# Transformer layer with causal attention, gated convolution and gated feed-forward network

A Trainium2 kernel in Tile, and a series of changes to it. Each change is traced through the code, then its result is given.

The kernel runs one layer on 256 tokens of width 1024, with the fp32 matmul operands split into a high and a low F32R part and their products formed as three TensorE matmuls into PSUM. Packed weights arrive in chunks of up to 2048 columns; ScalarE writes nearly all of the units' high parts and VectorE their low parts into tiles of 11 slots per tag. `slot` issues one unit's products, then the ScalarE and VectorE work registered for that unit, with steps that `on` takes from `STEPS` mapped to a unit and a part of its slot. Attention probabilities of pair `p` pass through `PT`, a region of the tile `vpt`, as a high part from `probs_h` and a low part from `probs_l`. Tile derives the semaphores from the order in which the code accesses each tile, and hands out pool slots at first writes.

## The inputs

The reference program's inputs, by name, type and shape:

~~~text
x: float32 [1, 256, 1024]
positions: int32 [1, 256]
w_in: float32 [1, 1024, 5120]
b_gate: float32 [1, 2048]
w_attn_out: float32 [1, 512, 1024]
conv_w_mix: float32 [1, 3, 512]
w_conv_out: float32 [1, 512, 1024]
w_o: float32 [1, 1024, 1024]
ln1_g: float32 [1, 1024]
ln1_b: float32 [1, 1024]
w_up: float32 [1, 1024, 5632]
conv_w_ffn: float32 [1, 3, 5632]
w_down: float32 [1, 2816, 1024]
ln2_g: float32 [1, 1024]
ln2_b: float32 [1, 1024]
~~~

## The kernel

This version passes the check below. Parts that the changes do not touch are left out, as marked.

~~~python
import math
from contextlib import ExitStack
import concourse.bass as bass
import concourse.tile as tile
from concourse import mybir
from concourse._compat import with_exitstack
F32 = mybir.dt.float32
F32R = mybir.dt.float32r
BF16 = mybir.dt.bfloat16
I32 = mybir.dt.int32
U16 = mybir.dt.uint16
AF = mybir.ActivationFunctionType
ALU = mybir.AluOpType
P = 128
S = 256
D = 1024
KT = D // P
H = 8
HD = 64
AW = 512
CW = 512
DFF = 2816
NP = DFF // P
ALPHA = 2.0 ** 0.25
EPS = 1e-5
SCALE = 1.0 / math.sqrt(HD)
NEG = -1e30
INV_FREQ = [1.0, 0.1939227432012558, 0.03760603070259094, 0.007292664609849453,
            0.0014142135623842478, 0.00027424818836152554, 5.318295734468848e-05,
            1.0313385246263351e-05]
TWO_PI = 6.283185307179586
PI_LO = 3.1415925
MAGIC = 12582912.0
def two_pi_parts(n, bits):
    parts, rest = [], TWO_PI
    for _ in range(n):
        e = math.floor(math.log2(rest))
        q = 2.0 ** (e - bits + 1)
        c = math.floor(rest / q) * q
        parts.append(c)
        rest -= c
    parts.append(rest)
    return parts
CHUNK = 2048
PIECES = {0: (0, 512, 768, 1280, 1792), 1: (0, 768, 1792), **{c: (0, 1024, 2048) for c in range(36, 41)}}
OFF_B, OFF_C, OFF_H, OFF_G = 3 * AW, 3 * AW + CW, 3 * AW + 2 * CW, 3 * AW + 3 * CW
TAIL = 8
LAST = 4
DOWNS = {3: 2, 4: 1, 5: 2, 6: 2, 7: 1, 8: 2, 9: 2, 10: 2}
def ffn_order():
    out, d = [], 0
    for c in range(NP // 2):
        out.extend(("up", c, v) for v in range(4))
        for _ in range(DOWNS.get(c, 0)):
            out.append(("dn", d, 0))
            d += 1
    out.extend(("dn", i, 0) for i in range(d, NP))
    assert d == NP - TAIL
    return out
def plan():
    chunks, units, first = [], [], {}
    def chunk(*us):
        c, off = len(chunks), 0
        chunks.append([])
        for k, n, blocks in us:
            chunks[c].append(len(units))
            units.append((c, off, k, n, blocks))
            off += k * n
        assert off <= CHUNK
    def mark(name):
        first[name] = len(units)
    def rows(w, k):
        chunk(*[(1, D, [(w, k + u, k + u + 1, 0, D)]) for u in range(2)])
# ... lines 74 to 108 left out
def transfers(chunks, units):
    out, at = [], 0
    for c, us in enumerate(chunks):
# ... lines 112 to 115 left out
        for a, b in zip(cuts, cuts[1:]):
            out[c].append((a, b, at))
            at += P * (b - a)
    return out
@with_exitstack
def layer_kernel(ctx: ExitStack, tc: tile.TileContext, x, wpack, cpack, b_gate, ln1_g, ln1_b, ln2_g, ln2_b, out):
    nc = tc.nc
    cst = ctx.enter_context(tc.tile_pool(name="cst", bufs=1))
    big = ctx.enter_context(tc.tile_pool(name="big", bufs=1))
    wp = ctx.enter_context(tc.tile_pool(name="wp", bufs=1))
    tmp = ctx.enter_context(tc.tile_pool(name="tmp", bufs=1))
    psum = ctx.enter_context(tc.tile_pool(name="psum", bufs=4, space=bass.MemoryType.PSUM))
    single = ExitStack()
    ps_pool = single.enter_context(tc.tile_pool(name="qk", bufs=2, space=bass.MemoryType.PSUM))
    ctx.enter_context(tc.manual_schedule())
    def acc_bank(name):
        return psum.tile([P, 512], F32, tag="acc", name=name)
    def ps_bank(name):
        return ps_pool.tile([P, 512], F32, tag="ps", name=name)
    def scratch(shape, name, bufs=None, tag="scr"):
        return tmp.tile(shape, F32, tag=tag, name=name, bufs=bufs or 5)
    halves = None
    xr = None
    RAW_BUFS, HL_BUFS = 4, 11
    RAW_HOMES = {4: "d8", 5: "e8", 6: "rows", 7: "x"}
    EARLY = RAW_BUFS + len(RAW_HOMES)
# ... lines 142 to 146 left out
    def issue_dma(c):
        c = min([c] + hold)
        while len(raws) <= c and len(raws) < len(chunks):
            i = len(raws)
            if i in RAW_HOMES:
                t = big.tile([P, CHUNK], F32, tag=RAW_HOMES[i], name=f"raw{i}")
            else:
                t = wp.tile([P, CHUNK], F32, tag="raw", name=f"raw{i}", bufs=RAW_BUFS)
            raws.append(t)
            for j, (a, b, off) in enumerate(blocks[i]):
                queue = nc.scalar if i == 0 and j % 2 else nc.sync
                queue.dma_start(t[:, a:b], wpack[off:off + P * (b - a)].rearrange("(p n) -> p n", p=P))
    def issue_ready():
        while len(raws) < len(chunks) and all(units[u]["l"] is not None for u in chunks[len(raws) - RAW_BUFS]):
            n = len(raws)
            issue_dma(n)
            if len(raws) == n:
                return
    def load_xr():
        nonlocal xr
        xr = big.tile([P, 2, D], F32, tag="x", name="xr")
        nc.sync.dma_start(xr, x[0].rearrange("(t p) d -> p t d", p=P))
    LAST_UNITS = [U["dn", i] for i in range(NP - LAST, NP)]
    negmean = cst.tile([P, LAST], F32, name="negmean")
    def alloc(u, part, tag):
        k, n = units[u]["shape"]
        units[u][part] = wp.tile([P, k, n], F32R, tag=tag, name=f"{tag}{u}", bufs=HL_BUFS)
    def split_start(u):
        issue_dma(units[u]["chunk"] + RAW_BUFS - 1)
        alloc(u, "h", "wh")
        alloc(u, "l", "wl")
        return units[u]["h"], units[u]["l"]
    def split_h(u):
        issue_dma(units[u]["chunk"] + RAW_BUFS - 1)
        alloc(u, "h", "wh")
        if u in LAST_UNITS:
            j = LAST_UNITS.index(u)
            nc.scalar.activation(units[u]["h"], raw_of(u), AF.Identity, bias=negmean[:, j:j + 1])
        else:
            nc.scalar.activation(units[u]["h"], raw_of(u), AF.Copy)
        if u + MEAN_AHEAD in LAST_UNITS:
            row_mean(u + MEAN_AHEAD)
    MEAN_AHEAD = 3
    def row_mean(u):
        j = LAST_UNITS.index(u)
        raw = raw_of(u)[:, 0]
        nc.scalar.activation(raw, raw, AF.Copy, accum_out=negmean[:, j:j + 1])
        nc.gpsimd.tensor_scalar(negmean[:, j:j + 1], negmean[:, j:j + 1], -1.0 / D, None, op0=ALU.mult)
    def split_l(u):
        alloc(u, "l", "wl")
        if u in LAST_UNITS:
            j = LAST_UNITS.index(u)
            nc.vector.scalar_tensor_tensor(units[u]["l"], raw_of(u), negmean[:, j:j + 1], units[u]["h"].bitcast(F32),
                                           op0=ALU.add, op1=ALU.subtract)
        else:
            nc.vector.tensor_tensor(units[u]["l"], raw_of(u), units[u]["h"].bitcast(F32), op=ALU.subtract)
    def raw_of(u):
        un = units[u]
        k, n = un["shape"]
        return raws[un["chunk"]][:, un["off"]:un["off"] + k * n].rearrange("p (k n) -> p k n", k=k)
    def split_part(u, k0, k1, eng=None):
        un = units[u]
        hl_split(un["h"][:, k0:k1], un["l"][:, k0:k1], raw_of(u)[:, k0:k1], eng)
    def split(u, eng=None):
        if u < len(units) and units[u]["h"] is None:
            split_start(u)
            split_part(u, 0, units[u]["shape"][0], eng)
        elif u < len(units) and units[u]["l"] is None:
            split_l(u)
    def low(l, src, h):
        nc.vector.tensor_tensor(l, src, h.bitcast(F32), op=ALU.subtract)
    def hl_split(h, l, src, eng=None):
        nc.scalar.activation(h, src, AF.Copy)
        (eng or nc.vector).tensor_tensor(l, src, h.bitcast(F32), op=ALU.subtract)
    issue_dma(1)
    warm = acc_bank("warm")
    def warm_up(n):
        some = nc.const_aps.tensor(1.0, (P, P), BF16)
        for i in range(n):
            nc.tensor.matmul(warm[:, 0:P], some, some, start=True, stop=True)
    warm_up(31)
    mask = scratch([P, 512], "mask", tag="fc", bufs=2)
    for c in range(3):
        nc.gpsimd.memset(mask[:, c * P:(c + 1) * P], 0.0)
    nc.gpsimd.affine_select(out=mask[:, 256:384], in_=mask[:, 256:384], compare_op=ALU.is_ge, fill=NEG, base=0,
                            pattern=[[-1, P]], channel_multiplier=1)
    nc.gpsimd.affine_select(out=mask[:, 0:128], in_=mask[:, 0:128], compare_op=ALU.is_ge, fill=NEG, base=0,
                            pattern=[[-1, P]], channel_multiplier=1)
    MASK = [mask[:, 0:128], mask[:, 128:384]]
    PCOL = [slice(0, 128), slice(128, 384)]
    neghalf = cst.tile([P, 1], F32, name="neghalf")
    nc.gpsimd.memset(neghalf, -0.5)
    neghalf2 = cst.tile([P, 1], F32, name="neghalf2")
    invf = cst.tile([P, 8], F32, name="invf")
    for i, f in enumerate(INV_FREQ):
        nc.gpsimd.memset(invf[:, i:i + 1], f)
    consts = cst.tile([P, 146 + 2 * KT], F32, name="consts")
    nc.sync.dma_start(consts, cpack)
    posi = consts[:, 144:146].bitcast(I32)
    LN1G, LN1B = (consts[:, 146 + i * KT:146 + (i + 1) * KT] for i in range(2))
    xT = big.tile([P, KT, 2, S], F32R, tag="xT", name="xT")
    xh, xl = xT[:, :, 0], xT[:, :, 1]
    def w_ffn(tap, j):
        return consts[:, tap * 44 + j:tap * 44 + j + 1]
    def w_mix(tap, j):
        return consts[:, 132 + tap * 4 + j:133 + tap * 4 + j]
    cs = cst.tile([P, 2, 2, 8], F32, name="cs")
    RT = {}
    def rope_tables(part):
# ... lines 256 to 259 left out
        if part == 1:
            n, r = RT["n"], RT["r"]
            for c in parts[1:]:
                nc.vector.scalar_tensor_tensor(r, n, -c, r, op0=ALU.mult, op1=ALU.add)
            nc.vector.tensor_scalar(r[:, 0], r[:, 0], math.pi / 2, None, op0=ALU.add)
            nc.vector.tensor_scalar(r, r, PI_LO, -PI_LO, op0=ALU.min, op1=ALU.max)
# ... lines 266 to 270 left out
        nc.vector.tensor_tensor(ang, posf[:, :, None].to_broadcast([P, 2, 8]),
                                invf[:, None, :].to_broadcast([P, 2, 8]), op=ALU.mult)
        n = RT["n"] = temps[:, 18:50].rearrange("p (f t i) -> p f t i", f=2, t=2)
        r = RT["r"] = temps[:, 50:82].rearrange("p (f t i) -> p f t i", f=2, t=2)
        for f, ph in ((0, 0.25), (1, 0.0)):
            nc.vector.tensor_scalar(n[:, f], ang, 1.0 / TWO_PI, ph, op0=ALU.mult, op1=ALU.add)
        nc.vector.tensor_scalar(n, n, MAGIC, MAGIC, op0=ALU.add, op1=ALU.subtract)
        for f in range(2):
            nc.vector.scalar_tensor_tensor(r[:, f], n[:, f], -parts[0], ang, op0=ALU.mult, op1=ALU.add)
    def mm3(o, ah, al, bh, bl, start, stop):
        nc.tensor.matmul(o, ah, bh, start=start, stop=False)
        nc.tensor.matmul(o, ah, bl, start=False, stop=False)
        nc.tensor.matmul(o, al, bh, start=False, stop=stop)
    def unit_rows(u, k0, banks, ah, al, first, last, ts=(0, 1)):
        un = units[u]
        nk = un["shape"][0]
        for t in ts:
            for k in range(nk):
                mm3(banks[t], ah[:, k0 + k, t * P:(t + 1) * P], al[:, k0 + k, t * P:(t + 1) * P],
                    un["h"][:, k, :], un["l"][:, k, :], first and k == 0, last and k == nk - 1)
    LA = 4
    MIXW = (0, 0, 0, 0)
    MIXS = (10, 10, 8, 11)
    YH = (5, 6, 7, 8, 8, 9, 10, 10, 11, 11, 12, 13, 13, 14, 14, 15, 16, 17, 17, 18, 18, 18, 18, 18)
    YL = (4, 5, 6, 7, 8, 8, 9, 10, 10, 11, 11, 11, 12, 13, 13, 14, 14, 16, 17, 17, 18, 18, 18, 18)
    QK = [ps_pool.tile([P, 2, AW], F32, tag="qk", name=f"qk{t}") for t in range(2)]
    qkH = qkHT = None
    qkT = big.tile([P, 2, 2, KT, P], F32R, tag="b16", name="qkT")
    vpt = big.tile([P, 3584], F32R, tag="c16", name="vpt")
    vp = vpt[:, 0:2048].rearrange("p (t g n) -> p t g n", t=2, g=4)
    PT = vpt[:, 2048:3584].rearrange("p (a j n) -> p a j n", a=2, j=2)
    aT = yT = None
    def qk_plain(t, m):
        nonlocal qkH
        if qkH is None:
            qkH = big.tile([P, 2, 2, 2 * AW], U16, tag="rows", name="qkH")
# ... lines 307 to 321 left out
    def qk_transpose(t):
        nonlocal qkHT
        if qkHT is None:
            qkHT = big.tile([P, 2, 16, P], U16, tag="x", name="qkHT")
        nc.sync.dma_start_transpose(qkHT[:, t], qkH[:, t].rearrange("p w n -> p (w n)"))
    QW = {}
# ... lines 328 to 335 left out
    def qk_part(a, e, t):
        return qkT[:, a, t].rearrange("p (m g) q -> p m (g q)", m=2)[:, :, e * 256:(e + 1) * 256]
    def qk_h(e, t):
        nc.scalar.activation(qk_part(0, e, t), QW[e, t], AF.Copy)
    def qk_l(e, t):
        low(qk_part(1, e, t), QW[e, t], qk_part(0, e, t))
    SB, SM, PR = {}, {}, {}
# ... lines 343 to 355 left out
    def masked(p):
        st = tmp.tile([P, 16], F32, tag="st", name=f"st{p}", bufs=4)
        if p == 2:
            SM["late"] = big.tile([P, 2, 2, 384], F32, tag="rows", name="sm23")
# ... lines 360 to 386 left out
    def words(p):
        return PR[p][0].rearrange("p j n -> p (j n)").bitcast(U16).rearrange("p (n h) -> p h n", h=2)
    def probs_halves(p):
        nonlocal halves
        if p == 0:
            halves = big.tile([P, 2, 1536], U16, tag="x", name="halves")
        nc.vector.tensor_copy(halves[:, 0].rearrange("p (h n) -> p h n", h=2), words(p))
    def probs_T(p):
        nc.sync.dma_start_transpose(halves[:, 1].rearrange("p (m q) -> p m q", q=P), halves[:, 0])
# ... lines 396 to 401 left out
    def probs_h(p):
        nc.scalar.activation(PT[:, 0], PR[p][0], AF.Copy)
    def probs_l(p):
        low(PT[:, 1], PR[p][0], PT[:, 0])
    def attend(p):
# ... lines 407 to 411 left out
    def attend_out(p):
        PR[p, "c"] = [scratch([P, 2, S], f"ac{p}_{j}") for j in range(2)]
        for j in range(2):
            nc.scalar.activation(PR[p, "c"][j][0:HD], PR[p, "o"][j][HD:P], AF.Copy)
    def attend_sum(p):
        c, o = PR[p, "c"], PR[p, "o"]
        for j in range(2):
            nc.vector.tensor_tensor(c[0][j * HD:(j + 1) * HD], o[j][0:HD], c[j][0:HD], op=ALU.add)
        nc.vector.tensor_tensor(c[0][:, 0], c[0][:, 0], c[0][:, 1], op=ALU.add)
    def attend_h(p):
        nonlocal aT
        if aT is None:
            aT = big.tile([P, 4, 2, S], F32R, tag="d8", name="aT")
        nc.scalar.activation(aT[:, p, 0, :], PR[p, "c"][0][:, 0], AF.Copy)
    def attend_l(p):
        low(aT[:, p, 1, :], PR[p, "c"][0][:, 0], aT[:, p, 0, :])
    beside = {}
    def at(u, part, f, *a):
        beside.setdefault(u, {}).setdefault(part, []).append((f, a))
    def at_once(u, part, f, *a):
        beside.setdefault(u, {}).setdefault(part, []).insert(0, (f, a))
    done = {"h": 0, "l": 0}
    SPLIT_LAST = U[("up", 0)] + 2
    def slot(u, products=None):
        if products:
            products()
        mine = beside.pop(u, {})
        for f, a in mine.get("pe", []) + mine.get("act", []):
            f(*a)
        ahead = AHEAD[u - C0] if 0 <= u - C0 < len(AHEAD) else (LA + 1, LA)
        while done["h"] <= min(u + ahead[0], SPLIT_LAST):
            if units[done["h"]]["h"] is None:
                split_h(done["h"])
            done["h"] += 1
        for f, a in mine.get("act2", []) + mine.get("first", []):
            f(*a)
        while done["l"] <= min(u + ahead[1], SPLIT_LAST):
            if units[done["l"]]["l"] is None:
                split_l(done["l"])
            done["l"] += 1
        for f, a in mine.get("dve", []):
            f(*a)
    def v_parts(t):
        o = vp[:, t].rearrange("p g (a d) -> p g a d", d=HD)
        return o[:, :, 0:4:2], o[:, :, 1:4:2], banks[2][t].rearrange("p (g j d) -> p g j d", g=4, j=2)
    def evac_v():
        for t in range(2):
            h, _, b = v_parts(t)
            nc.scalar.activation(h, b, AF.Copy)
    def v_low(t):
        h, l, b = v_parts(t)
        low(l, b, h)
    def open_ps():
        nonlocal ps_pool
        single.close()
        ps_pool = single.enter_context(tc.tile_pool(name="ps", bufs=4, space=bass.MemoryType.PSUM))
    C0 = U[OFF_H]
    EARLY_SPLITS = C0 + 6
    STEPS = dict(vl=[3, 0],
             qw=[5, 7, 9, 13],
             qwE=[1, 1, 1, 0],
             qh=[7, 9, 11, 14],
             ql=[6, 9, 12, 16],
             s=[5, 11],
             m=[13, 17, 23, 24],
             e=[15, 21, 24, 31],
             n=[17, 23, 33, 37],
             w=[23, 25, 37, 43],
             wE=[0, 1, 0, 0],
             h=[24, 30, 38, 44],
             l=[25, 36, 39, 45],
             av=[13, 19, 22, 24],
             out=[26, 38, 44, 49],
             sum=[35, 42, 48, 51],
             ah=[41, 47, 50, 54],
             al=[44, 52, 53, 55],
             c1=[21, 35],
             c2a=[23, 26, 38, 41],
             c2d=[25, 29, 41, 44],
             c3=[35, 49],
# ... lines 492 to 504 left out
    AHEAD = list(zip(STEPS["lah"], STEPS["lal"]))
    def on(engine, step, f, *a):
        u, part = divmod(step, 2)
        at(C0 + u, (("act", "act2"), ("first", "dve"))[engine][part], f, *a)
    for t in range(2):
        at(C0, "first", rope, t)
        at(C0, "first", qk_transpose, t)
    for t in range(2):
        on(1, STEPS["vl"][t], v_low, t)
    at(C0 + 2, "first", open_ps)
    for i in range(4):
        on(STEPS["qwE"][i], STEPS["qw"][i], qk_words, i // 2, i % 2)
        on(0, STEPS["qh"][i], qk_h, i // 2, i % 2)
        on(1, STEPS["ql"][i], qk_l, i // 2, i % 2)
    for g in range(2):
        at(C0 + STEPS["s"][g], "pe", scores, (2 * g, 2 * g + 1))
    for p in range(4):
        on(1, STEPS["m"][p], masked, p)
        on(0, STEPS["e"][p], exps, p)
        on(1, STEPS["n"][p], normalize, p)
        on(1, STEPS["n"][p], probs_halves, p)
        on(1, STEPS["n"][p], probs_T, p)
        on(STEPS["wE"][p], STEPS["w"][p], probs_words, p)
        on(0, STEPS["h"][p], probs_h, p)
        on(1, STEPS["l"][p], probs_l, p)
        at(C0 + STEPS["av"][p], "pe", attend, p)
        on(0, STEPS["out"][p], attend_out, p)
        on(1, STEPS["sum"][p], attend_sum, p)
        on(0, STEPS["ah"][p], attend_h, p)
        on(1, STEPS["al"][p], attend_l, p)
    def x_split(k):
        issue_dma(max(k + RAW_BUFS - 1, min(k, RAW_BUFS) + EARLY - 1))
        if k == 1:
            nc.vector.tensor_copy(xh[:, k, :], raws[k][:, 0:S])
            low(xl[:, k, :], raws[k][:, 0:S], xh[:, k, :])
        else:
            hl_split(xh[:, k, :], xl[:, k, :], raws[k][:, 0:S])
    def qkv_split(k):
        if k < KT:
# ... lines 544 to 551 left out
    def qkv_weights(k, m):
        ua, ub = (units[U["qkv"] + 3 * k + 1 + e] for e in range(2))
        return (ub["h"][:, 0, :], ub["l"][:, 0, :]) if m == 2 else (ua["h"][:, m, :], ua["l"][:, m, :])
# ... lines 555 to 561 left out
    def low_last(k, m):
        for p in (0, 2, 1):
            qkv_passes(k, m, (0, 1), (p,))
    w0, wh0, wl0 = (a[:, 0] for a in (raw_of(1), *split_start(1)))
    def first_q(c, ps):
        cc = slice(c * 256, c * 256 + 256)
        for p in ps:
            for t in range(2):
                nc.tensor.matmul(banks[0][t][:, cc], (xl if p == 2 else xh)[:, 0, t * P:(t + 1) * P],
                                 (wl0 if p == 1 else wh0)[:, cc], start=c == 0 and p == 0, stop=False)
    issue_dma(EARLY - 1)
    nc.scalar.activation(xh[:, 0, :], raws[0][:, 0:S], AF.Copy)
    nc.vector.tensor_copy(wh0[:, 0:256], w0[:, 0:256])
    nc.vector.tensor_tensor(xl[:, 0, :], raws[0][:, 0:S], xh[:, 0, :].bitcast(F32), op=ALU.subtract)
    first_q(0, (0,))
    nc.scalar.activation(wh0[:, 256:512], w0[:, 256:512], AF.Copy)
    first_q(1, (0,))
    for c in range(2):
        first_q(c, (2,))
    for c in range(2):
        cc = slice(c * 256, c * 256 + 256)
        low(wl0[:, cc], w0[:, cc], wh0[:, cc])
        first_q(c, (1,))
    w1, h1, l1 = (a[:, 1] for a in (raw_of(1), units[1]["h"], units[1]["l"]))
    nc.scalar.activation(h1[:, 0:256], w1[:, 0:256], AF.Copy)
    nc.vector.tensor_copy(h1[:, 256:512], w1[:, 256:512])
    low(l1, w1, h1)
    low_last(0, 1)
    w2, h2, l2 = (a[:, 0] for a in (raw_of(2), *split_start(2)))
    nc.scalar.activation(h2[:, 0:256], w2[:, 0:256], AF.Copy)
    nc.vector.tensor_copy(h2[:, 256:512], w2[:, 256:512])
    low(l2, w2, h2)
    low_last(0, 2)
    qkv_split(1)
    qkv_split(2)
    for k in range(1, KT):
        for m in range(3):
            if KT - 3 <= k < KT - 1 and m < 2:
                split(C0 + 2 * (k - KT + 3) + m)
            if k == 1:
                low_last(k, m)
            elif k < KT - 1:
                qkv_passes(k, m, (0, 1), (0, 1, 2))
            elif m < 2:
                if m == 0:
                    for u in range(C0 + 4, EARLY_SPLITS):
                        split(u)
                qkv_passes(k, m, (0, 1), (0, 1, 2))
# ... lines 610 to 618 left out
    CB = {}
    z16 = big.tile([P, 4096], U16, tag="e8", name="z16")
    b16 = big.tile([P, 4096], U16, tag="d8", name="b16")
    def planes(a):
        return a.rearrange("p (w n) -> p w n", w=2)
    def h_copy(t):
        CB["z", t] = scratch([P, 512], f"cz{t}")
        nc.scalar.activation(CB["z", t], CB["h"][t], AF.Copy)
    def z_mul(t):
        nc.vector.tensor_tensor(CB["z", t], CB["c"][t], CB["z", t], op=ALU.mult)
    def z_halves(t):
        dst, src = planes(z16[:, t * 1024:(t + 1) * 1024]), CB["z", t].bitcast(U16).rearrange("p (n w) -> p w n", w=2)
        if STEPS["zhE"][t]:
            nc.vector.tensor_copy(dst, src)
        else:
            nc.scalar.activation(dst, src, AF.Copy)
    def turn(t, a):
        nc.sync.dma_start_transpose(a[:, 2048:].rearrange("p (m t q) -> p m t q", t=2, q=P)[:, :, t], a[:, t * 1024:(t + 1) * 1024])
    def turned(a, pr):
        return planes(a[:, 2048:])[:, :, pr * 512:(pr + 1) * 512].rearrange("p w (e s) -> p w e s", e=2)
    def join(eng, dst, src):
        if eng:
            nc.vector.tensor_copy(dst, src)
        else:
            nc.scalar.activation(dst.rearrange("p w e s -> p e s w"), src.rearrange("p w e s -> p e s w"), AF.Copy)
    def conv1(pr):
        z = CB["z", "T", pr] = scratch([P, 2, S + 2], f"z{pr}", tag="z", bufs=1)
        nc.vector.memset(z[:, :, 0:2], 0.0)
        dst = z.rearrange("p e s -> p (e s)").bitcast(U16).rearrange("p (e s w) -> p w e s", e=2, w=2)[:, :, :, 2:S + 2]
        join(STEPS["c1E"][pr], dst, turned(z16, pr))
    def b_halves(t):
        nc.scalar.activation(planes(b16[:, t * 1024:(t + 1) * 1024]), CB["b"][t].bitcast(U16).rearrange("p (n w) -> p w n", w=2), AF.Copy)
        turn(t, b16)
    def b_words(pr):
        CB["b", pr] = scratch([P, 2, S], f"cb{pr}")
        dst = CB["b", pr].rearrange("p e s -> p (e s)").bitcast(U16).rearrange("p (e s w) -> p w e s", e=2, w=2)
        join(STEPS["bjE"][pr], dst, turned(b16, pr))
    def conv2_act(pr, e):
        if e == 0:
            CB["t", pr] = scratch([P, 2, S], f"ct{pr}")
        nc.scalar.activation(CB["t", pr][:, e], CB["z", "T", pr][:, e, 2:S + 2], AF.Copy, scale=w_mix(2, 2 * pr + e))
    def conv2_dve(pr, e):
        z, t = CB["z", "T", pr], CB["t", pr]
        for tap in (1, 0):
            nc.vector.scalar_tensor_tensor(t[:, e], z[:, e, tap:S + tap], w_mix(tap, 2 * pr + e), t[:, e],
                                           op0=ALU.mult, op1=ALU.add)
    def conv3(pr):
        t = CB["t", pr]
        nc.vector.tensor_tensor(t, CB["b", pr], t, op=ALU.mult)
    def conv4_act(pr):
        nonlocal yT
        if yT is None:
            yT = big.tile([P, 4, 2, S], F32R, tag="e8", name="yT")
        nc.scalar.activation(yT[:, 2 * pr:2 * pr + 2, 0, :], CB["t", pr], AF.Copy)
    def conv4_dve(pr):
        low(yT[:, 2 * pr:2 * pr + 2, 1, :], CB["t", pr], yT[:, 2 * pr:2 * pr + 2, 0, :])
# ... lines 675 to 689 left out
    GB = {}
    gates = None
    def bias_load(nb):
        b = GB["bias", nb] = scratch([P, 512], f"bg{nb}", tag="fc", bufs=2)
        nc.sync.dma_start(b, bass.AP(tensor=b_gate.tensor, offset=b_gate.offset + nb * 512, ap=[[0, P], [1, 512]]))
    def gate_part(nb, t):
        return gates[:, t, nb * 512:(nb + 1) * 512]
    def gate_add(nb, t):
        nonlocal gates
        if gates is None:
            gates = big.tile([P, 2, 2 * D], F32, tag="b16", name="gates")
        nc.vector.tensor_tensor(gate_part(nb, t), GB[nb][t], GB["bias", nb], op=ALU.add)
    def gate(nb, t):
        nc.scalar.activation(gate_part(nb, t), gate_part(nb, t), AF.Sigmoid)
# ... lines 704 to 713 left out
    def load_ln(tag, name, vectors):
        t = big.tile([P, 2, D], F32, tag=tag, name=name)
        for i, g in enumerate(vectors):
            nc.sync.dma_start(t[:, i, :], bass.AP(tensor=g.tensor, offset=g.offset, ap=[[0, P], [1, D]]))
        return t
    def load_ln1():
        nonlocal ln1
        ln1 = load_ln("rows", "ln1", (ln1_g, ln1_b))
# ... lines 722 to 727 left out
    mT = big.tile([P, 2, KT, S], F32R, tag="c16", name="mT")
    mix16 = big.tile([P, 4, 2, 1024], U16, tag="xT", name="mix16")
    Y0, W0 = U["co", 0], U["wo"]
    M = {}
    def mix_mul(t, nh, e):
        m = M[t, nh, "m", e] = scratch([P, 512], f"m{t}{nh}{e}")
        nc.vector.tensor_tensor(m, gate_part(2 * e + nh, t), M.pop((t, nh, e)), op=ALU.mult)
    def mix_add(t, nh):
        m = M[t, nh, "m", 0]
        nc.vector.tensor_tensor(m, m, M.pop((t, nh, "m", 1)), op=ALU.add)
    def mix_half(t, nh, turned):
        return mix16[:, 2 * t + nh, turned]
    def mix_halves(t, nh):
        nc.scalar.activation(planes(mix_half(t, nh, 0)), M.pop((t, nh, "m", 0)).bitcast(U16).rearrange("p (n w) -> p w n", w=2), AF.Copy)
        nc.sync.dma_start_transpose(mix_half(t, nh, 1).rearrange("p (m q) -> p m q", q=P), mix_half(t, nh, 0))
# ... lines 743 to 748 left out
    def mix_part(a, t, nh):
        return mT[:, a, 4 * nh:4 * nh + 4, t * P:(t + 1) * P]
    def mix_h(t, nh):
        nc.scalar.activation(mix_part(0, t, nh), M[t, nh, "w"].rearrange("p (j t) -> p j t", t=P), AF.Copy)
    def mix_l(t, nh):
        low(mix_part(1, t, nh), M[t, nh, "w"].rearrange("p (j t) -> p j t", t=P), mix_part(0, t, nh))
# ... lines 755 to 762 left out
    Y = {}
    def y_at(s, part, f, *a):
        Y.setdefault((s, part), []).append((f, a))
# ... lines 766 to 774 left out
    def y_slot(s, h, l):
# ... lines 776 to 781 left out
        while done["h"] <= h:
            if units[done["h"]]["h"] is None:
                split_h(done["h"])
            done["h"] += 1
        for f, a in mine.get("act2", []) + mine.get("first", []) + Y.pop((s, "first"), []):
            f(*a)
        while done["l"] <= l:
# ... lines 789 to 800 left out
    pairs = ctx.enter_context(tc.tile_pool(name="pairs", bufs=2, space=bass.MemoryType.PSUM))
    def ps_pair(name):
        return pairs.tile([P, 2, 512], F32, tag="pair", name=name)
    def norm_stats(r, stats, pieces):
        mv = tmp.tile([P, 4], F32, tag="mv", name="mv", bufs=4)
        nc.vector.bn_aggr(mv[:, 0:2], stats[:, 0:pieces, :])
        nc.gpsimd.tensor_tensor(mv[:, 3:4], mv[:, 1:2], neghalf, op=ALU.pow)
        return mv
    def norm_apply(o, r, mv, g, b):
        nc.vector.scalar_tensor_tensor(o, r, mv[:, 0:1], g, op0=ALU.subtract, op1=ALU.mult)
        nc.vector.scalar_tensor_tensor(o, o, mv[:, 3:4], b, op0=ALU.mult, op1=ALU.add)
    x1 = big.tile([P, 2, D], F32, tag="d8", name="x1")
    x1T = big.tile([P, KT, 2, S], F32R, tag="xT", name="x1T")
    def with_eps(stats):
        nc.vector.tensor_scalar(stats[:, 0, 2:3], stats[:, 0, 2:3], EPS * D, None, op0=ALU.add)
    def residual(t, nh, bank, res, r, stats, piece, c0, c1):
        nc.vector.scalar_tensor_tensor(r[:, c0:c1], res[:, t, c0:c1], ALPHA, bank[:, c0 - nh * 512:c1 - nh * 512],
                                       op0=ALU.mult, op1=ALU.add)
        nc.vector.bn_stats(stats[:, piece, :], r[:, c0:c1])
        if piece == 0:
            with_eps(stats)
    def wo_rows(k, t, banks, nhs=(0, 1)):
        un = units[U["wo"] + k]
        for nh in nhs:
            mm3(banks[nh], mT[:, 0, k, t * P:(t + 1) * P], mT[:, 1, k, t * P:(t + 1) * P],
                un["h"][:, 0, nh * 512:(nh + 1) * 512], un["l"][:, 0, nh * 512:(nh + 1) * 512], k == 0, k == 7)
    r1 = [xr[:, t] for t in range(2)]
    st1 = [tmp.tile([P, 4, 6], F32, tag="stats", name=f"stats{t}", bufs=2) for t in range(2)]
# ... lines 829 to 831 left out
            wo_rows(4 * (k // 4) + 2 * (k % 2) + i, 0, banks, (k // 2 % 2,))
        y_slot(16 + k, Y0 + YH[16 + k], Y0 + YL[16 + k])
        if k == 3:
            nc.scalar.activation(neghalf2, neghalf, AF.Silu)
        if k == 5:
            residual(0, 0, banks[0], xr, r1[0], st1[0], 0, 0, 512)
    residual(0, 1, banks[1], xr, r1[0], st1[0], 1, 512, 1024)
    mv0 = norm_stats(r1[0], st1[0], 2)
    assert not beside
    banks = [acc_bank(f"o1{nh}") for nh in range(2)]
    u0 = U[("up", 0)]
    for k in range(4):
        wo_rows(k, 1, banks)
    X1_PIECES = (0, 256, 512, D)
    X1H = {}
    mv1 = [mv0]
    def x1_half(t, i, turned):
        if t not in X1H:
            X1H[t] = big.tile([P, 2, 2048], U16, tag="e8", name=f"x1h{t}")
        return X1H[t][:, turned, 2 * X1_PIECES[i]:2 * X1_PIECES[i + 1]]
    def norm_part(t, i, between=None, *a):
        cc = slice(X1_PIECES[i], X1_PIECES[i + 1])
        if t == 0:
            norm_apply(x1[:, t, cc], r1[t][:, cc], mv1[t], ln1[:, 0, cc], ln1[:, 1, cc])
        else:
            nc.vector.tensor_scalar(x1[:, t, cc], r1[t][:, cc], mv1[t][:, 0:1], mv1[t][:, 3:4], op0=ALU.subtract, op1=ALU.mult)
        if between:
            between(*a)
        nc.scalar.activation(x1_half(t, i, 0).rearrange("p (w n) -> p w n", w=2),
                             x1[:, t, cc].bitcast(U16).rearrange("p (n w) -> p w n", w=2), AF.Copy)
        nc.sync.dma_start_transpose(x1_half(t, i, 1).rearrange("p (m q) -> p m q", q=P), x1_half(t, i, 0))
    def x1_high(t, i):
        n = X1_PIECES[i + 1] - X1_PIECES[i]
        js = slice(X1_PIECES[i] // P, X1_PIECES[i + 1] // P)
        w = scratch([P, n], f"x1w{t}{i}")
        nc.scalar.activation(w.bitcast(U16).rearrange("p (n w) -> p n w", w=2),
                             x1_half(t, i, 1).rearrange("p (w n) -> p n w", w=2), AF.Copy)
        ts, w = slice(t * P, (t + 1) * P), w.rearrange("p (j t) -> p j t", t=P)
        for j in range(js.start, js.stop) if t else ():
            o = w[:, j - js.start]
            nc.scalar.activation(o, o, AF.Identity, scale=LN1G[:, j:j + 1], bias=LN1B[:, j:j + 1])
        nc.scalar.activation(x1T[:, js, 0, ts], w, AF.Copy)
        return x1T[:, js, 1, ts], w, x1T[:, js, 0, ts]
    FT = {}
    PB = {}
    def f_tile(i):
        g = i // 8
        if g not in FT:
            FT[g] = big.tile([P, 8, 2, S], F32R, tag=("b16", "c16", "b16")[g], name=f"f{g}")
        return FT[g][:, i % 8]
    def ffn1_act(i):
        PB["c", i] = scratch([P, 2, S], f"fc{i}", tag="fc", bufs=2)
        for a, j in ((0, i), (1, NP + i)):
            nc.scalar.activation(PB["c", i][:, a], PB[i][:, a * S:(a + 1) * S], AF.Copy, scale=w_ffn(2, j))
    def ffn1_dve(i):
        pb = PB[i]
        for a, j in ((0, i), (1, NP + i)):
            c = PB["c", i][:, a]
            nc.vector.scalar_tensor_tensor(c[:, 1:S], pb[:, a * S:a * S + S - 1], w_ffn(1, j), c[:, 1:S],
                                           op0=ALU.mult, op1=ALU.add)
            nc.vector.scalar_tensor_tensor(c[:, 2:S], pb[:, a * S:a * S + S - 2], w_ffn(0, j), c[:, 2:S],
                                           op0=ALU.mult, op1=ALU.add)
    def ffn2_act(i):
        PB["s", i] = scratch([P, S], f"fs{i}")
        nc.scalar.activation(PB["s", i], PB["c", i][:, 0], AF.Silu)
    def ffn2_dve(i):
        PB["f", i] = scratch([P, S], f"ff{i}")
        nc.vector.tensor_tensor(PB["f", i], PB.pop(("s", i)), PB.pop(("c", i))[:, 1], op=ALU.mult)
    def ffn3_act(i):
        nc.scalar.activation(f_tile(i)[:, 0, :], PB["f", i], AF.Copy)
    def ffn3_dve(i):
        ft = f_tile(i)
        nc.vector.tensor_tensor(ft[:, 1, :], PB.pop(("f", i)), ft[:, 0, :].bitcast(F32), op=ALU.subtract)
    UT = {}
    def rows_halves(c, t):
        if c not in UT:
            UT[c] = big.tile([P, 4096], U16, tag=("rows", "x")[c % 2], name=f"up16_{c}")
# ... lines 909 to 921 left out
    def nothing(*_):
        pass
    def words_act(i):
        if JOIN[i] == 0:
            rows_words(i // 2, i % 2, 0)
    def words_dve(i):
        if JOIN[i] == 1:
            rows_words(i // 2, i % 2, 1)
    def rows_act(c):
        for t in range(2):
            rows_halves(c, t)
    JOIN = {i: 1 for i in range(NP)}
    FFN = ((nothing, nothing), (ffn1_act, ffn1_dve), (ffn2_act, ffn2_dve), (ffn3_act, ffn3_dve),
# ... lines 935 to 969 left out
    def block_rows(c, v, t, bank):
        unit_rows(U[("up", c)] + v, 2 * v, {t: bank}, x1T[:, :, 0], x1T[:, :, 1], v == 0, v == 3, ts=(t,))
    dacc = [[acc_bank(f"d{t}{nh}") for nh in range(2)] for t in range(2)]
    def down(i, ts=(0, 1), nhs=(0, 1)):
        un = units[U["dn", i]]
        ft = f_tile(i)
        for t in ts:
            for nh in nhs:
                mm3(dacc[t][nh], ft[:, 0, t * P:(t + 1) * P], ft[:, 1, t * P:(t + 1) * P],
                    un["h"][:, 0, nh * 512:(nh + 1) * 512], un["l"][:, 0, nh * 512:(nh + 1) * 512],
                    i == 0, i == (NP - 1 if t == 0 else NP - LAST - 1))
    def down_on(i, bank, c0, c1):
        un = units[U["dn", i]]
# ... lines 983 to 988 left out
    for kind, c, v in ffn_order()[8:]:
        seq.append(("u", (c, v), U[("up", c)] + v) if kind == "up" else ("d" if c < NP - TAIL else "t", c, U["dn", c]))
    tail_from = len(seq) - TAIL
    steps = {}
    def step(k, *stages):
        steps.setdefault(k, []).extend(stages)
    def tile_steps(k, i):
        step(k, (5, i))
        for st in (1, 2, 3):
            step(k + st, (st, i))
# ... lines 999 to 1006 left out
    for kind, i, u in seq:
        if u not in seen:
            seen.append(u)
        ahead_of.append(len(seen))
    done = {}
    def wanted(k, n):
        if k < half_steps:
            return min(16, (9, 9, 10)[k - 5] - (n == LA) if k < 8 else k + 3 - (n == LA))
        return ahead_of[min(len(seq) - 1, k + n)]
    def slot(k, stages):
        if k >= half_steps:
            issue_ready()
        for st, i in stages:
            FFN[st][0](i)
        la = LA + (k >= 18) + (k >= 22) + (k >= 30) + (k >= 56)
        while done["h"] < wanted(k, la + 1):
            split_h(seen[done["h"]])
            done["h"] += 1
        first = k >= tail_from + 2
        for st, i in stages if first else ():
            FFN[st][1](i)
        while done["l"] < wanted(k, la):
            split_l(seen[done["l"]])
            done["l"] += 1
        for st, i in () if first else stages:
            FFN[st][1](i)
    done.update(h=8, l=8)
    for c in range(4):
        issue_dma(units[u0 + 2 * c]["chunk"] + RAW_BUFS - 1)
    PB["rows", 0], PB["rows", 1] = ([ps_pair(f"u{c}_0")[:, 0], acc_bank(f"u{c}_1")] for c in range(2))
    hold.append(units[u0 + 16]["chunk"])
    for k, (kind, i, u) in enumerate(seq[:tail_from]):
        if k == half_steps:
            hold.clear()
        if kind == "h":
            c, v, t = i
            block_rows(c, v, t, PB["rows", c][t])
            if k == 5:
                low(*x1_high(1, 2))
            if k in (8, 9):
                rows_halves(k - 8, 0)
# ... lines 1048 to 1058 left out
        else:
            down(i)
        slot(k, steps.pop(k, []))
        if k == 40:
            ln2 = load_ln("e8", "ln2", (ln2_g, ln2_b))
    T0 = NP - TAIL
    for k in range(TAIL):
        if k == TAIL - 2:
            down(T0, (1,), (0,))
            down(T0 + 1, (1,), (0,))
        down(T0 + k, (0,), (0, 1) if k < TAIL - 2 else (0,))
        slot(tail_from + k, steps.pop(tail_from + k, []))
    assert not steps
    for k in range(TAIL - 2, TAIL):
        down(T0 + k, (0,), (1,))
    for nh in range(2):
        for k in range(2 - 2 * nh, TAIL - LAST):
            down(T0 + k, (1,), (nh,))
    sums = tmp.tile([P, 8], F32, tag="sums", name="sums", bufs=1)
    def seed(c, o, bank, cc):
        nc.vector.scalar_tensor_tensor(o, x1[:, 1, cc], ALPHA, bank, op0=ALU.mult, op1=ALU.add, accum_out=sums[:, c:c + 1])
    cols3 = (slice(0, 512), slice(512, 768), slice(768, D))
    pairs = [ps_pair(f"e{c}") for c in range(2)]
    tail_banks = (dacc[1][0], *(pair[:, 0, 0:256] for pair in pairs))
    r0 = x1[:, 0]
    stats = tmp.tile([P, 4, 6], F32, tag="stats", name="rstats", bufs=2)
# ... lines 1085 to 1088 left out
    for c in range(2):
        cc = slice(c * 512, (c + 1) * 512)
        norm_apply(r0[:, cc], r0[:, cc], mv, ln2[:, 0, cc], ln2[:, 1, cc])
        if c == 0:
            for e in (1, 2):
                seed(e, tail_banks[e], dacc[1][1][:, 256 * e - 256:256 * e], cols3[e])
            nc.vector.tensor_tensor(sums[:, 3:4], sums[:, 1:2], sums[:, 2:3], op=ALU.add)
            nc.vector.tensor_scalar(sums[:, 4:5], sums[:, 0:1], sums[:, 3:4], -1.0 / D, op0=ALU.add, op1=ALU.mult)
    nc.sync.dma_start(out[0, 0:P, :], r0)
    for bank, cc in zip(tail_banks, cols3):
        for i in range(NP - LAST, NP):
            down_on(i, bank, cc.start, cc.stop)
    res = wp.tile([P, CHUNK], F32, tag="raw", name="res", bufs=RAW_BUFS)
    stats = tmp.tile([P, 4, 6], F32, tag="stats", name="rstats1", bufs=2)
    mv = tmp.tile([P, 4], F32, tag="mv", name="mv", bufs=4)
    def scaled(c):
        nc.vector.scalar_tensor_tensor(res[:, cols3[c]], tail_banks[c], sums[:, 4:5], ln2[:, 0, cols3[c]],
                                       op0=ALU.add, op1=ALU.mult)
    for piece, bank in enumerate((tail_banks[0][:, 0:256], tail_banks[0][:, 256:512], *tail_banks[1:])):
        nc.vector.bn_stats(stats[:, piece, :], bank)
        if piece == 1:
            with_eps(stats)
        if piece in (1, 2):
            scaled(piece - 1)
    nc.vector.bn_aggr(mv[:, 0:2], stats)
    nc.gpsimd.tensor_tensor(mv[:, 3:4], mv[:, 1:2], neghalf, op=ALU.pow)
    scaled(2)
    for cc in (slice(0, 256), slice(256, 640), slice(640, D)):
        nc.vector.scalar_tensor_tensor(res[:, cc], res[:, cc], mv[:, 3:4], ln2[:, 1, cc], op0=ALU.mult, op1=ALU.add)
        nc.sync.dma_start(out[0, P:2 * P, cc], res[:, cc])
_INS = ['x', 'b_gate', 'ln1_g', 'ln1_b', 'ln2_g', 'ln2_b']
def packed(inputs):
    import numpy as np
    f = {k: np.asarray(v) for k, v in inputs.items()}
    mats = dict(xT=f["x"][0].T, w_in=f["w_in"][0], ao=f["w_attn_out"][0], co=f["w_conv_out"][0], w_o=f["w_o"][0],
                w_up=f["w_up"][0], w_dn=f["w_down"][0])
    chunks, units, _ = plan()
# ... lines 1126 to 1137 left out
def kernel(**inputs):
# ... lines 1139 to 1143 left out
    for name, a in {**{n: np.ascontiguousarray(inputs[n]) for n in _INS}, **packed(inputs)}.items():
        arrays[f"in_{name}"] = a
        aps[name] = nc.dram_tensor(f"in_{name}", a.shape, mybir.dt.from_np(a.dtype), kind="ExternalInput").ap()
    o = nc.dram_tensor("out_0", (1, S, D), F32, kind="ExternalOutput").ap()
# ... lines 1148 to 1152 left out
~~~

## The check

Each version is built for the chip and then run in the instruction-level simulator with its race detector on. The run must end, and the outputs must be finite and agree with the reference within bounds. A version can fail by a data race (a PSUM bank conflict among them), a semaphore race, a deadlock, NaN or inf, wrong values, a read of memory that it has not written, or a refusal by the build. The simulator fills memory that was never written with NaN and refuses most reads of bytes that still belong to an earlier tile. Tile gives a tile its slot at its first write; tiles of one tag take their slots in the order in which the code first writes them, while other ready work may be reordered; a deadlock over slots is found when the kernel is built.

## Change 1, to the kernel above

This one passes the check and is taken as given; a later change starts from it.

~~~diff
--- before.py
+++ after.py
@@ -168,6 +168,7 @@
         nc.sync.dma_start(xr, x[0].rearrange("(t p) d -> p t d", p=P))
     LAST_UNITS = [U["dn", i] for i in range(NP - LAST, NP)]
     negmean = cst.tile([P, LAST], F32, name="negmean")
+    unread = []
     def alloc(u, part, tag):
         k, n = units[u]["shape"]
         units[u][part] = wp.tile([P, k, n], F32R, tag=tag, name=f"{tag}{u}", bufs=HL_BUFS)
@@ -181,17 +182,12 @@
         alloc(u, "h", "wh")
         if u in LAST_UNITS:
             j = LAST_UNITS.index(u)
+            if j == 0:
+                unread.append(big.tile([P, D], F32, tag="x", name="unread"))
+            nc.scalar.activation(unread[0], raw_of(u)[:, 0], AF.Copy, scale=-1.0 / D, accum_out=negmean[:, j:j + 1])
             nc.scalar.activation(units[u]["h"], raw_of(u), AF.Identity, bias=negmean[:, j:j + 1])
         else:
             nc.scalar.activation(units[u]["h"], raw_of(u), AF.Copy)
-        if u + MEAN_AHEAD in LAST_UNITS:
-            row_mean(u + MEAN_AHEAD)
-    MEAN_AHEAD = 3
-    def row_mean(u):
-        j = LAST_UNITS.index(u)
-        raw = raw_of(u)[:, 0]
-        nc.scalar.activation(raw, raw, AF.Copy, accum_out=negmean[:, j:j + 1])
-        nc.gpsimd.tensor_scalar(negmean[:, j:j + 1], negmean[:, j:j + 1], -1.0 / D, None, op0=ALU.mult)
     def split_l(u):
         alloc(u, "l", "wl")
         if u in LAST_UNITS:
@@ -237,6 +233,9 @@
     neghalf = cst.tile([P, 1], F32, name="neghalf")
     nc.gpsimd.memset(neghalf, -0.5)
     neghalf2 = cst.tile([P, 1], F32, name="neghalf2")
+    ones32 = cst.tile([P, 2], F32, name="ones32")
+    nc.gpsimd.memset(ones32, 1.0)
+    ones = cst.tile([P, 2], F32R, name="ones")
     invf = cst.tile([P, 8], F32, name="invf")
     for i, f in enumerate(INV_FREQ):
         nc.gpsimd.memset(invf[:, i:i + 1], f)
@@ -1065,14 +1064,13 @@
     for k in range(TAIL):
         if k == TAIL - 2:
             down(T0, (1,), (0,))
-            down(T0 + 1, (1,), (0,))
         down(T0 + k, (0,), (0, 1) if k < TAIL - 2 else (0,))
         slot(tail_from + k, steps.pop(tail_from + k, []))
     assert not steps
     for k in range(TAIL - 2, TAIL):
         down(T0 + k, (0,), (1,))
     for nh in range(2):
-        for k in range(2 - 2 * nh, TAIL - LAST):
+        for k in range(1 - nh, TAIL - LAST):
             down(T0 + k, (1,), (nh,))
     sums = tmp.tile([P, 8], F32, tag="sums", name="sums", bufs=1)
     def seed(c, o, bank, cc):
~~~

## Change 2, to the kernel above

~~~diff
--- before.py
+++ after.py
@@ -42,7 +42,7 @@
     parts.append(rest)
     return parts
 CHUNK = 2048
-PIECES = {0: (0, 512, 768, 1280, 1792), 1: (0, 768, 1792), **{c: (0, 1024, 2048) for c in range(36, 41)}}
+PIECES = {0: (0, 256, 512, 768, 1280, 1792), 1: (0, 768, 1792), **{c: (0, 1024, 2048) for c in range(36, 40)}}
 OFF_B, OFF_C, OFF_H, OFF_G = 3 * AW, 3 * AW + CW, 3 * AW + 2 * CW, 3 * AW + 3 * CW
 TAIL = 8
 LAST = 4
@@ -224,7 +224,7 @@
         some = nc.const_aps.tensor(1.0, (P, P), BF16)
         for i in range(n):
             nc.tensor.matmul(warm[:, 0:P], some, some, start=True, stop=True)
-    warm_up(31)
+    warm_up(28)
     mask = scratch([P, 512], "mask", tag="fc", bufs=2)
     for c in range(3):
         nc.gpsimd.memset(mask[:, c * P:(c + 1) * P], 0.0)
@@ -573,15 +573,11 @@
     nc.scalar.activation(xh[:, 0, :], raws[0][:, 0:S], AF.Copy)
     nc.vector.tensor_copy(wh0[:, 0:256], w0[:, 0:256])
     nc.vector.tensor_tensor(xl[:, 0, :], raws[0][:, 0:S], xh[:, 0, :].bitcast(F32), op=ALU.subtract)
-    first_q(0, (0,))
-    nc.scalar.activation(wh0[:, 256:512], w0[:, 256:512], AF.Copy)
-    first_q(1, (0,))
-    for c in range(2):
-        first_q(c, (2,))
-    for c in range(2):
-        cc = slice(c * 256, c * 256 + 256)
-        low(wl0[:, cc], w0[:, cc], wh0[:, cc])
-        first_q(c, (1,))
+    first_q(0, (0, 2))
+    low(wl0[:, 0:256], w0[:, 0:256], wh0[:, 0:256])
+    first_q(0, (1,))
+    hl_split(wh0[:, 256:512], wl0[:, 256:512], w0[:, 256:512])
+    first_q(1, (0, 2, 1))
     w1, h1, l1 = (a[:, 1] for a in (raw_of(1), units[1]["h"], units[1]["l"]))
     nc.scalar.activation(h1[:, 0:256], w1[:, 0:256], AF.Copy)
     nc.vector.tensor_copy(h1[:, 256:512], w1[:, 256:512])
@@ -1113,7 +1109,7 @@
     nc.vector.bn_aggr(mv[:, 0:2], stats)
     nc.gpsimd.tensor_tensor(mv[:, 3:4], mv[:, 1:2], neghalf, op=ALU.pow)
     scaled(2)
-    for cc in (slice(0, 256), slice(256, 640), slice(640, D)):
+    for cc in (slice(0, 384), slice(384, 768), slice(768, D)):
         nc.vector.scalar_tensor_tensor(res[:, cc], res[:, cc], mv[:, 3:4], ln2[:, 1, cc], op0=ALU.mult, op1=ALU.add)
         nc.sync.dma_start(out[0, P:2 * P, cc], res[:, cc])
 _INS = ['x', 'b_gate', 'ln1_g', 'ln1_b', 'ln2_g', 'ln2_b']
~~~

The change recuts the loads of chunks 0 and 40, shortens `warm_up`, finishes the first column half of the first q product before the second, and recuts the last output stores. Two things are to be checked: whether the matmul with `start` comes before every other product in each bank of `banks[0]`, and whether each half of `wh0` and `wl0` is written before `first_q` reads it.

`first_q` passes `start=c == 0 and p == 0`, so only the products of `c` 0 and `p` 0 start, one for each `t`. The calls are now `first_q(0, (0, 2))`, `first_q(0, (1,))` and `first_q(1, (0, 2, 1))`, which puts the starting product first of six in each `banks[0][t]`. By the Trainium skill's page "PSUM", a start clears the written bits of the whole 2 KiB bank, and matmuls complete in program order. Columns 256 to 511 are therefore clear when `c` 1 begins: its first product overwrites there and the next two add.

`nc.vector.tensor_copy(wh0[:, 0:256], w0[:, 0:256])` stands before `first_q(0, (0, 2))`, and so do the writes of `xh` and `xl`. `low(wl0[:, 0:256], w0[:, 0:256], wh0[:, 0:256])` stands before `first_q(0, (1,))`. `hl_split` writes both second halves before `first_q(1, (0, 2, 1))`. Each read follows its write, and Tile supplies the wait.

The five pieces of chunk 0 run from 0 to 1792 without a gap, and the output cuts 0, 384, 768 and `D` cover every column.

Verdict: it passes the check.

Result: the version passed the check.

## Change 3, on top of change 2

~~~diff
--- before.py
+++ after.py
@@ -526,7 +526,10 @@
         on(1, STEPS["n"][p], probs_T, p)
         on(STEPS["wE"][p], STEPS["w"][p], probs_words, p)
         on(0, STEPS["h"][p], probs_h, p)
-        on(1, STEPS["l"][p], probs_l, p)
+        if p:
+            on(1, STEPS["l"][p], probs_l, p)
+        else:
+            at(C0 + STEPS["l"][p], "first", probs_l, p)
         at(C0 + STEPS["av"][p], "pe", attend, p)
         on(0, STEPS["out"][p], attend_out, p)
         on(1, STEPS["sum"][p], attend_sum, p)
~~~

The change registers `probs_l` for `p` equal to 0 directly through `at`, under unit `C0 + STEPS["l"][p]` and part `"first"`, in place of going through `on`. Two things are to be checked: whether `PT[:, 1]` holds the low part of pair 0 when `attend(0)` reads it, and whether `PT[:, 0]` holds the high part of pair 0 when `probs_l(0)` reads it.

`STEPS["l"][0]` is 25, a step count. `on` halves it: `u, part = divmod(step, 2)` gives unit 12, part 1, so the version it starts from issues `probs_l(0)` in the `"dve"` part of slot `C0 + 12`. The new line adds 25 to `C0` undivided, which puts `probs_l(0)` in slot `C0 + 25`. `STEPS["av"][0]` is 13 and is used directly as a unit, so `attend(0)` is issued in the `"pe"` part of slot `C0 + 13`.

`PT[:, 1]` is columns 2816 to 3583 of `vpt`, and no printed line but that of `probs_l` writes it. The earliest such write is now `probs_l(1)`, step 36, in slot `C0 + 18`. When `attend(0)` is issued there is no earlier writer for Tile to make it wait on, so its matmuls read 768 columns that nothing has written.

The second place is broken too. `probs_h` of pairs 1, 2 and 3 runs in slots `C0 + 15`, `C0 + 19` and `C0 + 22`, so `probs_l(0)` would find pair 3 in `PT[:, 0]`. The read by `attend(0)` comes twelve slots earlier and is met first.

Verdict: it reads memory that it has not written, or goes out of bounds.

Result: the version read memory that it had not written, or went out of bounds.

~~~text
RuntimeError: Attempt to read data for sbuf tensor vpt_143 (id: 17) accessed memory that's partially uninitialized
~~~

## Change 4, on top of change 1

~~~diff
--- before.py
+++ after.py
@@ -180,14 +180,18 @@
     def split_h(u):
         issue_dma(units[u]["chunk"] + RAW_BUFS - 1)
         alloc(u, "h", "wh")
-        if u in LAST_UNITS:
-            j = LAST_UNITS.index(u)
-            if j == 0:
-                unread.append(big.tile([P, D], F32, tag="x", name="unread"))
-            nc.scalar.activation(unread[0], raw_of(u)[:, 0], AF.Copy, scale=-1.0 / D, accum_out=negmean[:, j:j + 1])
-            nc.scalar.activation(units[u]["h"], raw_of(u), AF.Identity, bias=negmean[:, j:j + 1])
-        else:
+        if u not in LAST_UNITS:
             nc.scalar.activation(units[u]["h"], raw_of(u), AF.Copy)
+            return
+        j = LAST_UNITS.index(u)
+        if j == 0:
+            unread.append(big.tile([P, D], F32, tag="x", name="unread"))
+            row_mean(0)
+        nc.scalar.activation(units[u]["h"], raw_of(u), AF.Identity, bias=negmean[:, j:j + 1])
+        if j + 1 < LAST:
+            row_mean(j + 1)
+    def row_mean(j):
+        nc.scalar.activation(unread[0], raw_of(LAST_UNITS[j])[:, 0], AF.Copy, scale=-1.0 / D, accum_out=negmean[:, j:j + 1])
     def split_l(u):
         alloc(u, "l", "wl")
         if u in LAST_UNITS:
@@ -837,6 +841,7 @@
     residual(0, 1, banks[1], xr, r1[0], st1[0], 1, 512, 1024)
     mv0 = norm_stats(r1[0], st1[0], 2)
     assert not beside
+    nc.scalar.activation(ones, ones32, AF.Copy)
     banks = [acc_bank(f"o1{nh}") for nh in range(2)]
     u0 = U[("up", 0)]
     for k in range(4):
@@ -1021,7 +1026,7 @@
         while done["h"] < wanted(k, la + 1):
             split_h(seen[done["h"]])
             done["h"] += 1
-        first = k >= tail_from + 2
+        first = k >= tail_from
         for st, i in stages if first else ():
             FFN[st][1](i)
         while done["l"] < wanted(k, la):
~~~

The change computes each later row mean one last unit ahead through `row_mean`, writes `ones` from `ones32`, and puts the FFN's VectorE stages before `split_l` from `tail_from` on. Two things are to be checked: whether the raw chunk of `LAST_UNITS[j + 1]` has been issued when `row_mean(j + 1)` reads it, and whether the new VectorE order leaves no cycle of waits with ScalarE and TensorE.

`split_h(u)` opens with `issue_dma(units[u]["chunk"] + RAW_BUFS - 1)`, which issues chunks through three beyond that of `u`; `hold.clear()` has run at `half_steps`. A down unit is 1024 columns wide, so a chunk of 2048 holds two, and the four units of `LAST_UNITS`, which end `ffn_order`, fill two chunks. The chunk of `LAST_UNITS[j + 1]` is that of `u` or the next one, so its tile is in `raws` and its load is already issued. `row_mean(0)` makes the first write of `unread` ahead of the first last unit's high part, the point at which the version it starts from asks for that slot.

`seq` holds 16 `"h"` steps, one per `(c, v, t)` of two blocks, and the 58 entries of `ffn_order()[8:]`, so `tail_from` is 74 - 8 = 66. At `k` 65, `la` is 8, and `wanted(65, 8)` reads `ahead_of[73]`, the last entry. Every `split_h` is issued by slot 64 and every `split_l` by slot 65. From slot 66 on both `while` loops are empty, so the new bound of `first` moves no VectorE instruction past another and adds no wait.

Verdict: it passes the check.

Result: the version passed the check.

## Change 5, to the kernel above

~~~diff
--- before.py
+++ after.py
@@ -42,7 +42,7 @@
     parts.append(rest)
     return parts
 CHUNK = 2048
-PIECES = {0: (0, 512, 768, 1280, 1792), 1: (0, 768, 1792), **{c: (0, 1024, 2048) for c in range(36, 41)}}
+PIECES = {0: (0, 256, 512, 768, 1280, 1792), 1: (0, 768, 1792), **{c: (0, 1024, 2048) for c in range(36, 40)}}
 OFF_B, OFF_C, OFF_H, OFF_G = 3 * AW, 3 * AW + CW, 3 * AW + 2 * CW, 3 * AW + 3 * CW
 TAIL = 8
 LAST = 4
@@ -479,7 +479,7 @@
              w=[23, 25, 37, 43],
              wE=[0, 1, 0, 0],
              h=[24, 30, 38, 44],
-             l=[25, 36, 39, 45],
+             l=[24, 36, 39, 45],
              av=[13, 19, 22, 24],
              out=[26, 38, 44, 49],
              sum=[35, 42, 48, 51],
@@ -1113,7 +1113,7 @@
     nc.vector.bn_aggr(mv[:, 0:2], stats)
     nc.gpsimd.tensor_tensor(mv[:, 3:4], mv[:, 1:2], neghalf, op=ALU.pow)
     scaled(2)
-    for cc in (slice(0, 256), slice(256, 640), slice(640, D)):
+    for cc in (slice(0, 384), slice(384, 768), slice(768, D)):
         nc.vector.scalar_tensor_tensor(res[:, cc], res[:, cc], mv[:, 3:4], ln2[:, 1, cc], op0=ALU.mult, op1=ALU.add)
         nc.sync.dma_start(out[0, P:2 * P, cc], res[:, cc])
 _INS = ['x', 'b_gate', 'ln1_g', 'ln1_b', 'ln2_g', 'ln2_b']
~~~

The change recuts the loads of chunks 0 and 40, moves `probs_l(0)` from step 25 to step 24, and recuts the last output stores. Two things are to be checked: whether `probs_h(0)` is written ahead of `probs_l(0)` within the slot that they share, and whether `packed` and `layer_kernel` place every piece of `wpack` at the same offsets.

Step 24 is unit 12, part 0, by `divmod(step, 2)`. For ScalarE that part is `"act"`, where `probs_h(0)` already stands; for VectorE it is `"first"`, where `probs_l(0)` now goes. `slot` runs `mine.get("pe", []) + mine.get("act", [])`, then the `split_h` loop, then the `"act2"` and `"first"` entries. `probs_h(0)` is issued before `probs_l(0)`, and Tile makes the read of `PT[:, 0]` wait for it. `attend(0)` follows in slot `C0 + 13`, after both parts.

`transfers(chunks, units)` appends `(a, b, at)` and advances `at += P * (b - a)`. It takes only what `plan()` builds without arguments, so every call yields one list of offsets, and `issue_dma` loads by such triples. For chunk 0 the new cut splits a piece at element 128 * 256 = 32768; the next pieces start at 65536, 98304 and 163840 under either cut, and the chunk ends at 128 * 1792 = 229376. Cutting chunk 40 differently likewise leaves its total unchanged.

The output cuts 0, 384, 768 and `D` cover every column of `res`, each rewritten by VectorE just above its store.

Verdict: it passes the check.

Result: the version passed the check.

## Change 6, to the kernel above

~~~diff
--- before.py
+++ after.py
@@ -479,7 +479,7 @@
              w=[23, 25, 37, 43],
              wE=[0, 1, 0, 0],
              h=[24, 30, 38, 44],
-             l=[25, 36, 39, 45],
+             l=[24, 36, 39, 45],
              av=[13, 19, 22, 24],
              out=[26, 38, 44, 49],
              sum=[35, 42, 48, 51],
~~~

The change moves `probs_l(0)` from step 25 to step 24, from part `"dve"` to part `"first"` of the same slot. Two things are to be checked: whether `probs_h(0)` writes `PT[:, 0]` ahead of `probs_l(0)` in that slot, and whether the VectorE work now behind `probs_l(0)`, `split_l` included, can proceed without a cycle of waits.

`on` turns step 24 into unit 12, part 0: `"act"` for ScalarE and `"first"` for VectorE. `probs_h(0)` has step 24 in `h`, so it stands in `"act"` of slot `C0 + 12`. `slot` issues the `"act"` entries, then the `split_h` loop, and only then the `"first"` entries. `PT[:, 0]` is therefore written ahead of `probs_l(0)` in code order, and Tile makes VectorE wait for that write.

`probs_l(0)` reads `PR[0][0]` and `PT[:, 0]`; the first is also read by `probs_h(0)`, so once that has run both are ready. `probs_h(0)` waits on `probs_words(0)`, step 23 with `wE` 0, issued on ScalarE in slot `C0 + 11`, whose transpose is issued at step 17. Both precede slot `C0 + 12`.

`low` declares no tile: `vpt` holds its slot already, and no `attend` has yet read `PT[:, 1]`. The Trainium skill's page "PSUM" calls the VectorE queue strict FIFO, so `masked(3)`, `split_l` and the `"dve"` entries stand behind `probs_l(0)`; nothing that it waits for stands among them, and no circle forms.

Verdict: it passes the check.

Result: the version passed the check.

## Change 7, to the kernel above

~~~diff
--- before.py
+++ after.py
@@ -526,7 +526,10 @@
         on(1, STEPS["n"][p], probs_T, p)
         on(STEPS["wE"][p], STEPS["w"][p], probs_words, p)
         on(0, STEPS["h"][p], probs_h, p)
-        on(1, STEPS["l"][p], probs_l, p)
+        if p:
+            on(1, STEPS["l"][p], probs_l, p)
+        else:
+            at(C0 + STEPS["l"][p], "first", probs_l, p)
         at(C0 + STEPS["av"][p], "pe", attend, p)
         on(0, STEPS["out"][p], attend_out, p)
         on(1, STEPS["sum"][p], attend_sum, p)
@@ -1113,7 +1116,7 @@
     nc.vector.bn_aggr(mv[:, 0:2], stats)
     nc.gpsimd.tensor_tensor(mv[:, 3:4], mv[:, 1:2], neghalf, op=ALU.pow)
     scaled(2)
-    for cc in (slice(0, 256), slice(256, 640), slice(640, D)):
+    for cc in (slice(0, 384), slice(384, 768), slice(768, D)):
         nc.vector.scalar_tensor_tensor(res[:, cc], res[:, cc], mv[:, 3:4], ln2[:, 1, cc], op0=ALU.mult, op1=ALU.add)
         nc.sync.dma_start(out[0, P:2 * P, cc], res[:, cc])
 _INS = ['x', 'b_gate', 'ln1_g', 'ln1_b', 'ln2_g', 'ln2_b']
~~~

The change registers `probs_l(0)` directly through `at`, under unit `C0 + STEPS["l"][p]` and part `"first"`, and recuts the last output stores at columns 384 and 768. Two things are to be checked: whether `PT[:, 1]` holds the low part of pair 0 when `attend(0)` reads it, and whether every column of `res` in each new cut is final before its store.

`attend(0)` is registered at `C0 + STEPS["av"][0]`, unit `C0 + 13`, in part `"pe"`. `STEPS["l"][0]` is 25 and counts half units: `on` would split it by `divmod(step, 2)` into unit 12, part 1. The new line adds it to `C0` whole, so `probs_l(0)` is issued in slot `C0 + 25`, twelve slots after its reader.

`PT[:, 1]` is columns 2816 to 3583 of `vpt`, and no printed line but that of `probs_l` writes them. The first of these writes to be issued is that of pair 1, step 36, in slot `C0 + 18`. At slot `C0 + 13` Tile has no earlier write to order `attend(0)` behind, so TensorE reads columns that nothing has written. A later fault follows: in slot `C0 + 25`, `PT[:, 0]` holds pair 3, from `probs_h(3)` in slot `C0 + 22`. The read by `attend(0)` is met first.

At the second place, `scaled(0)`, `scaled(1)` and `scaled(2)` fill columns 0 to 1023 of `res` before the loop, and each pass rewrites `res[:, cc]` before storing the same `cc`. The cuts 0, 384, 768 and `D` leave no gap, so the stores are sound.

Verdict: it reads memory that it has not written, or goes out of bounds.

Result: the version read memory that it had not written, or went out of bounds.

~~~text
RuntimeError: Attempt to read data for sbuf tensor vpt_145 (id: 17) accessed memory that's partially uninitialized
~~~
